# A change to a kernel

A Trainium2 kernel in raw Bass for eight cores. Each change is traced through the code before it is run; then its result is given, and at the end why.

## The inputs

From the reference program:

~~~python
D_MODEL = 1024
BATCH = 2
SEQ = 16384
DEPTH = 2
DEC_BATCH = 8
DEC_SEQ = 16
PAST_LEN = 1024
CHUNK = 64
WINDOW = 128
N_WIN_CHUNKS = WINDOW // CHUNK
HEAD_DIM = 64
N_Q_HEADS = 8
N_KV_HEADS = 2
GROUP = N_Q_HEADS // N_KV_HEADS
ATTN_WIDTH = N_Q_HEADS * HEAD_DIM
KV_WIDTH = N_KV_HEADS * HEAD_DIM
POOL_WINDOWS = (2, 4, 8, 16)
N_POOL_GROUPS = 4
POOL_WIDTH = 512
POOL_GROUP_DIM = POOL_WIDTH // N_POOL_GROUPS
POOL_MAXW = max(POOL_WINDOWS)
POOL_HIST = POOL_MAXW - 1
N_BRANCHES = 2
IN_WIDTH = ATTN_WIDTH + 2 * KV_WIDTH + POOL_WIDTH + N_BRANCHES * D_MODEL
D_FF = 2816
CONV_WIDTH = 3
CONV_HIST = CONV_WIDTH - 1
EPS = 1e-6
NEG_INF = -1e30
kernel_name = "hybrid_streaming_swa_pool_convffn_step"
def setup_inputs(seed: int = 0) -> dict:
    key = jax.random.key(seed)
    ks = jax.random.split(key, 24)
    def nrm(k, shape, scale):
        return jax.random.normal(k, shape, jnp.float32) * scale
    return {
        'x_prompt': nrm(ks[0], (BATCH, SEQ, D_MODEL), 1.0),
        'x_sample': nrm(ks[1], (DEC_BATCH, DEC_SEQ, D_MODEL), 1.0),
        'cache_k': nrm(ks[2], (DEPTH, DEC_BATCH, WINDOW, N_KV_HEADS, HEAD_DIM), 1.0),
        'cache_v': nrm(ks[3], (DEPTH, DEC_BATCH, WINDOW, N_KV_HEADS, HEAD_DIM), 1.0),
        'state_pool': nrm(ks[4], (DEPTH, DEC_BATCH, POOL_HIST, POOL_WIDTH), 1.0),
        'state_conv': nrm(ks[5], (DEPTH, DEC_BATCH, CONV_HIST, 2 * D_FF), 1.0),
        'norm_mix': 1.0 + nrm(ks[6], (DEPTH, D_MODEL), 0.05),
        'w_in': nrm(ks[7], (DEPTH, D_MODEL, IN_WIDTH), D_MODEL ** -0.5),
        'q_norm': 1.0 + nrm(ks[8], (DEPTH, HEAD_DIM), 0.05),
        'k_norm': 1.0 + nrm(ks[9], (DEPTH, HEAD_DIM), 0.05),
        'sinks': nrm(ks[10], (DEPTH, N_Q_HEADS), 1.0),
        'w_pool': nrm(ks[11], (DEPTH, N_POOL_GROUPS, POOL_GROUP_DIM, POOL_GROUP_DIM), POOL_GROUP_DIM ** -0.5),
        'pool_scale': 1.0 + nrm(ks[12], (DEPTH, POOL_WIDTH), 0.05),
        'w_br_attn': nrm(ks[13], (DEPTH, ATTN_WIDTH, D_MODEL), ATTN_WIDTH ** -0.5),
        'w_br_pool': nrm(ks[14], (DEPTH, POOL_WIDTH, D_MODEL), POOL_WIDTH ** -0.5),
        'gate_bias': nrm(ks[15], (DEPTH, N_BRANCHES, D_MODEL), 0.01),
        'w_out': nrm(ks[16], (DEPTH, D_MODEL, D_MODEL), D_MODEL ** -0.5),
        'norm_ffn': 1.0 + nrm(ks[17], (DEPTH, D_MODEL), 0.05),
        'w_up': nrm(ks[18], (DEPTH, D_MODEL, 2 * D_FF), D_MODEL ** -0.5),
        'conv_w': nrm(ks[19], (DEPTH, CONV_WIDTH, 2 * D_FF), CONV_WIDTH ** -0.5),
        'conv_b': nrm(ks[20], (DEPTH, 2 * D_FF), 0.01),
        'w_down': nrm(ks[21], (DEPTH, D_FF, D_MODEL), D_FF ** -0.5),
    }
~~~

## The kernel

This version passes the check below. Parts that the changes do not touch are left out, as marked.

~~~python
from contextlib import ExitStack
import numpy as np
import concourse.bass as bass
import concourse.mybir as mybir
from concourse.bass_utils import run_bass_kernel_spmd
F32 = mybir.dt.float32
BF16 = mybir.dt.bfloat16
ACTF = mybir.ActivationFunctionType
ALU = mybir.AluOpType
NCORES = 8
D = 1024
KT = 8
OWN = 4096
HALO = 384
TS = 16
TP = HALO + OWN
TT = TP + TS
# ... lines 18 to 22 left out
NXS = 4
# ... lines 24 to 26 left out
class _Op:
    __slots__ = ("eng", "fn", "reads", "writes", "kind", "stream", "is_output", "eidx", "sidx",
                 "waits", "signal", "sig", "K", "epoch", "gidx", "chain", "alias",
                 "preds", "after", "succ", "left", "cost", "table", "size", "shared", "start", "end")
class _Probe:
# ... lines 32 to 34 left out
        self.ins = ()
        self.kw = {}
    def _take(self, what, kw, *names):
        self.what, self.out, self.ins, self.kw = what, kw["out"], [kw[n] for n in names if n in kw], kw
# ... lines 39 to 54 left out
    def dma_start(self, **kw):
        self._take("dma", kw, "in_")
    def memset(self, out, value):
        self._take("memset", {"out": out})
def _free(ap):
# ... lines 60 to 66 stand in the diff
    n = _free(p.out)
    op.table, op.size, op.shared = None, 0, False
    psum = any(r[0:2] == "ps" and r[2:].isdigit() for r in op.reads)
    if op.kind == "dma":
        op.size = max(int(np.prod(x.shape)) * (4 if x.dtype == F32 else 2) for x in (p.out, p.ins[0]))
        return 600.0 if op.eng == "pool" else 50.0
    if op.eng == "pe":
        if p.what == "transpose":
            return 56.0
        n = _free(p.ins[1])
# ... lines 77 to 83 stand in the diff
    if op.eng == "dve":
        op.shared = len(p.ins) == 2 and not psum
        if p.what == "tensor_copy" and p.ins[0].dtype == BF16:
            return n * 0.5 + 160
        return n / 0.96 + 165
    op.shared = True
    return n * (2.2 if p.what == "tensor_tensor" else 1.0) + 100
class Sched:
    ENGS = ["pe", "act", "dve", "pool", "sp"]
    def __init__(self, nc, es, nsem=4):
# ... lines 94 to 105 left out
        self.over = {}
# ... lines 107 to 119 left out
        o.chain = None
        self.ops.append(o)
        return o
    def dma(self, eng, fn, reads=(), writes=(), stream=None, is_output=False, chain=None):
        o = self.op(eng, fn, reads, writes)
        o.chain = chain
        o.kind = "dma"
        o.stream = stream
        o.is_output = is_output
        if stream not in self.stream_sem:
            self.stream_sem[stream] = self.es.enter_context(self.nc.semaphore(f"dsem_{stream}"))
            self.stream_cnt[stream] = 0
        o.sidx = self.stream_cnt[stream]
        self.stream_cnt[stream] += 1
        if is_output:
            self.out_streams.add(stream)
        return o
    def _edges(self):
# ... lines 138 to 140 left out
        for op in self.ops:
# ... lines 142 to 157 left out
            if op.kind == "dma":
# ... lines 159 to 163 left out
                while c is not None:
                    deps.pop(c, None)
                    c = c.chain
# ... lines 167 to 172 left out
    def arrange(self):
        self._edges()
        since = {e: [] for e in self.ENGS}
        for op in self.ops:
            op.cost = _estimate(op)
            op.succ = []
            op.after = [] if op.chain is None else [op.chain]
# ... lines 180 to 182 left out
            else:
                since[op.eng].append(op)
        for op in self.ops:
            op.left = len(op.preds) + len(op.after)
            for p in op.preds + op.after:
# ... lines 188 to 194 stand in the diff
            for p in op.preds:
                if p.kind != "dma" and p.eng == "pe" and op.eng == "pe":
                    t = max(t, p.start + p.cost)
                else:
                    t = max(t, p.end + (TO_PE if op.eng == "pe" else TO_OTHER))
# ... lines 200 to 205 stand in the diff
        order = []
        while len(order) < len(self.ops):
            t, e = min((max(free[e], min(x[0] for x in pend[e])), i) for i, e in enumerate(self.ENGS) if pend[e])
            e = self.ENGS[e]
            pick = min((x for x in pend[e] if x[0] <= t), key=lambda x: x[1])
            pend[e].remove(pick)
            op = pick[2]
            if op.table is not None and op.table != table:
                t += TABLE
                table = op.table
            op.start = t
            if op.shared:
                t = max(t, lock["pool" if e == "dve" else "dve"])
                lock[e] = t + op.cost
# ... lines 220 to 227 stand in the diff
                if q.left == 0:
                    released(q)
        self.ops = sorted(order, key=lambda o: (o.start, o.gidx))
    def _analyze(self):
# ... lines 232 to 236 left out
        for op in self.ops:
            deps = {}
            for r in op.reads:
                w = last_writer.get(r)
                if w is not None:
                    deps[w] = "raw"
                if r.startswith("ps"):
                    for rd in readers.get(r, ()):
                        if rd.eng != op.eng and rd not in deps:
                            deps[rd] = "rar"
            for wr in op.writes:
                w = last_writer.get(wr)
                if w is not None and w not in deps:
                    deps[w] = "waw"
                for rd in readers.get(wr, ()):
# ... lines 252 to 278 left out
            for Dp, t in deps.items():
# ... lines 280 to 289 left out
                cur = need.get(key)
# ... lines 291 to 304 left out
        for e in self.ENGS:
            for op in eng_ops[e]:
                if op.kind == "dma":
                    op.sig = (self.stream_sem[op.stream], 16 * (op.sidx + 1), 16)
                elif op.signal:
                    sem = self.eng_sems[e][op.epoch % self.nsem]
                    c = cnt.get(id(sem), 0) + 1
# ... lines 312 to 314 left out
    def emit(self):
# ... lines 316 to 318 left out
        def run(eh, name):
            for op in eng_ops[name]:
                for Dp in op.waits:
                    eh.wait_ge(Dp.sig[0], Dp.sig[1])
                ins = op.fn(eh)
                if op.sig is not None:
                    ins.then_inc(op.sig[0], op.sig[2])
# ... lines 326 to 328 left out
        with nc.Block() as block:
            @block.tensor
            def _(e):
                run(e, "pe")
            @block.scalar
            def _(e):
                run(e, "act")
            @block.vector
            def _(e):
                run(e, "dve")
            @block.gpsimd
            def _(e):
                run(e, "pool")
            @block.sync
            def _(e):
                run(e, "sp")
class Banks:
# ... lines 346 to 349 left out
        self.busy = set()
    def get(self):
        free = [b for b in range(self.n) if b not in self.busy]
        b = min(free, key=lambda x: self.rel[x])
        self.busy.add(b)
        return b
# ... lines 356 to 362 left out
    def put(self, *bs):
        for b in bs:
            self.clock += 1
            self.busy.discard(b)
            self.rel[b] = self.clock
# ... lines 368 to 373 left out
def build_nc():
    nc = bass.Bass("TRN2", target_bir_lowering=False)
    def din(name, shape, dt=F32):
        return nc.dram_tensor(name, list(shape), dt, kind="ExternalInput").ap()
    def dout(name, shape, dt=F32):
        return nc.dram_tensor(name, list(shape), dt, kind="ExternalOutput").ap()
# ... lines 380 to 404 left out
    xm = [nc.dram_tensor(f"xm{l}", [KT, 128, TT], F32, kind="Internal").ap() for l in range(2)]
    x1 = nc.dram_tensor("x1", [KT, 128, TT], F32, kind="Internal").ap()
    wb = nc.dram_tensor("wb", [2 * NU, 128, 4096], BF16, kind="Internal").ap()
    es = ExitStack()
    with es:
        S = Sched(nc, es)
        PB = Banks()
# ... lines 412 to 414 left out
        def alloc(name, shape, dt, phase="c"):
            n = int(np.prod(shape[1:])) * (4 if dt == F32 else 2)
# ... lines 417 to 419 left out
            t = nc.alloc_sbuf_tensor_at(name, list(shape), dt, offset=off)
            return t, off
        def sb(name, shape, dt):
            return alloc(name, shape, dt)[0]
        pv = sb("pv", [128, 2 * PVL], F32)
        hgb = sb("hgb", [128, 32], F32)
        esink = sb("esink", [128, 16], F32)
        epst = sb("epst", [128, 1], F32)
        hvt = sb("hvt", [128, 1], F32)
        invc = sb("invc_s", [128, 4, 16], F32)
        bones = sb("bones_s", [128, 128], BF16)
        ones = sb("ones_s", [128, 128], BF16)
        ident = sb("ident_s", [128, 128], BF16)
# ... lines 433 to 438 stand in the diff
        place["f"] = U0
        offs = {}
        def su(phase, name, shape, dt, res=None):
            t, off = alloc(name, shape, dt, phase)
            offs[name] = (phase, off)
            if res is None:
                res = [(name, 0, int(np.prod(shape[1:])) * (4 if dt == F32 else 2))]
            for (r, lo, hi) in res:
                S.region(r, off + lo, off + hi, phase)
            return t
# ... lines 449 to 467 left out
        def rows(name, n, size):
            return [(f"{name}{j}", j * size, (j + 1) * size) for j in range(n)]
        def over(name, base, delta, shape, dt, phase, res):
            off = offs[base][1] + delta
            t = nc.alloc_sbuf_tensor_at(name, list(shape), dt, offset=off)
            for (r, lo, hi) in res:
                S.region(r, off + lo, off + hi, phase)
            return t
        xn1 = su("m", "xn1", [128, KT, 512], BF16, rows("xn1_", KT, 1024))
        xn = [xn0, xn1]
# ... lines 478 to 484 stand in the diff
        Vw = [su("m", f"Vw{i}", [128, 4, 2, 66], BF16, rows(f"Vw{i}_", 4, 264)) for i in range(2)]
        pinb = [su("m", f"pinb{i}", [128, 528], F32, [(f"pinb{i}h", 0, 64), (f"pinb{i}", 64, 2112)]) for i in range(3)]
        win = [su("m", f"win{i}", [128, 528], F32) for i in range(2)]
        atok = [su("m", f"atok{i}", [128, 512], BF16) for i in range(2)]
        atok32 = over("atok32", "atok0", 0, [128, 512], F32, "b", [("atok32", 0, 2048)])
# ... lines 490 to 492 left out
        srt = [over(f"srt{i}", f"tg0{i}", 0, [128, 512], F32, "b", [(f"srt{i}", 0, 2048)]) for i in range(2)]
        sq = [over(f"sq{i}", f"tg1{i}", 0, [128, 512], BF16, "b", [(f"sq{i}", 0, 1024)]) for i in range(2)]
# ... lines 495 to 499 left out
        kg0 = su("m", "kg0", [128, HALO + TS], BF16)
        Vg0 = su("m", "Vg0", [128, 3, 2, 66], BF16, rows("Vg0_", 3, 264))
        Vsam = su("m", "Vsam", [128, 2, 66], BF16)
        o32 = su("m", "o32", [128, 128], F32)
        kn32s = su("m", "kn32s", [128, TS], F32)
        pss = su("m", "pss", [128, 4, 16], F32)
        phist = su("m", "phist", [128, 4, 16], F32, rows("ph", 4, 64))
        kn32p = su("m", "kn32p", [128, 128], F32)
        xnS = su("m", "xnS", [128, KT, 18], BF16, rows("xnS_", KT, 36))
        qS = su("m", "qS", [128, 4, 18], BF16)
        aTS = su("m", "aTS", [128, 4, 18], BF16)
# ... lines 511 to 518 stand in the diff
        xE = over("xE", "mixT", 4096, [128, KT, NE], BF16, "e", rows("xE_", KT, 2 * NE))
        dE = over("dE", "kn32p", 0, [128, 4, NE], BF16, "e", rows("dE", 4, 2 * NE))
        pS0, wS00, wS01 = [over(n, "tg01", 512 * i, [128, 4, 32], F32, "s", [(n, 0, 512)]) for i, n in enumerate(("pS0", "wS00", "wS01"))]
        wS0 = [wS00, wS01]
        q1 = over("q1", "w_out1", 0, [128, 4, 512], BF16, "s", rows("q1_", 4, 1024))
        onesf = over("onesf", "tg00", 0, [128, 128], F32, "s", [("onesf", 0, 512)])
        XG = 272
        xg0 = over("xg0", "mixT", 8192 - KT * XG * 2, [128, KT, XG], BF16, "g", rows("xg0_", KT, XG * 2))
        assert place["f"] <= offs["mixT"][1] + 8192 - KT * XG * 2, place
        psb = es.enter_context(nc.psum_tensor("psb", [128, 8, 512], F32))
        def pr(*bs):
            return [f"ps{b}" for b in bs]
# ... lines 531 to 534 left out
        def mm(out, lhsT, rhs, start, stop, reads, writes):
            S.op("pe", lambda e: e.matmul(out=out, lhsT=lhsT, rhs=rhs, start=start, stop=stop), reads=reads, writes=writes)
        def act(out, in_, func, reads, writes, **kw):
            S.op("act", lambda e: e.activation(out=out, in_=in_, func=func, **kw), reads=reads, writes=writes)
        def tt(eng, out, a, b, op, reads, writes):
            S.op(eng, lambda e: e.tensor_tensor(out=out, in0=a, in1=b, op=op), reads=reads, writes=writes)
        def stt(out, a, s, b, op0, op1, reads, writes):
            S.op("dve", lambda e: e.scalar_tensor_tensor(out=out, in0=a, scalar=s, in1=b, op0=op0, op1=op1),
                 reads=reads, writes=writes)
        def copy(eng, out, in_, reads, writes):
            S.op(eng, lambda e: e.tensor_copy(out=out, in_=in_), reads=reads, writes=writes)
        def dma(out, in_, reads, writes, stream, is_output=False, eng="sp", chain=None):
            return S.dma(eng, lambda e: e.dma_start(out=out, in_=in_), reads=reads, writes=writes, stream=stream,
                         is_output=is_output, chain=chain)
# ... lines 549 to 551 left out
        def load_first(n, after=()):
            i = UIDX[n]
            sz = UNITS[i][1]
            st = f"wf{wseq['n'] % NWS}"
            wseq["n"] += 1
            h = sz // 2
            c = dma(wt[n][:, 0:h], wun[i, :, 0:h], list(after), wres(n), st, eng="pool")
            dma(wt[n][:, h:sz], wun[i, :, h:sz], [], wres(n), st, eng="pool", chain=c)
        def load_w(l, *ns):
            for n in ns:
                i = l * NU + UIDX[n]
                sz = UNITS[UIDX[n]][1]
                st = f"w{wseq['n'] % NWS}"
                wseq["n"] += 1
                dma(wt[n][:, 0:sz], wb[i, :, 0:sz], [f"wb{i}"], wres(n), st, eng="act")
# ... lines 567 to 573 left out
        xst = {"n": 0}
        def xload(src, src_res, pair, segs, zero=None):
# ... lines 576 to 578 left out
            for (a, b, t) in segs:
                c = dma(xs[i][:, :, a:b], src[2 * pair:2 * pair + 2, :, t:t + b - a].rearrange("k p t -> p k t"),
                        src_res(pair, t, b - a), [f"xs{i}"], f"xs{i}", chain=c)
            if zero is not None:
                S.op("pool", lambda e: e.memset(xs[i][:, :, zero[0]:zero[1]], 0.0), writes=[f"xs{i}"])
# ... lines 584 to 586 left out
        chunks = {"xm0": [], "xm1": [], "x1": []}
        def res_of(nm):
            def f(pair, t, n):
                out = []
                for (lo, hi, tag) in chunks[nm]:
                    if t < hi and lo < t + n:
                        out.append(f"{nm}_{tag}_{pair}")
                assert out
                return out
            return f
        class NormJob:
            def __init__(self, src, src_res, segs, dst, dres, l, ni, zero=None, lead0=0, keep=None):
                self.keep = keep
                self.src, self.src_res, self.segs, self.dst, self.dres = src, src_res, segs, dst, dres
                self.l, self.ni, self.zero, self.lead0 = l, ni, zero, lead0
# ... lines 602 to 608 stand in the diff
                    A, B = self.A, self.B
                    if packed is not None:
                        src = packed[p, :, :, A:B]
                    else:
                        (a, b, c), = self.segs
                        src = self.src[2 * p:2 * p + 2, :, c:c + b - a].rearrange("k p t -> p k t")
                    dma(t[:, 2 * p:2 * p + 2, A:B], src, list(after), [f"{nm}{p}"], f"{nm}{p}")
                    return
# ... lines 617 to 650 stand in the diff
                    bk = self.bk
                else:
                    bk = PB.get()
                    mm(psb[:, bk, A:B], ones[:, :], nhl[:, 0, A:B], True, False, ["nh", "ones"], pr(bk))
                    mm(psb[:, bk, A:B], ones[:, :], nhl[:, 1, A:B], False, True, ["nl", "ones"], pr(bk))
                self.bk = bk
                act(psb[:, bk, A:B], psb[:, bk, A:B], ACTF.Ln, pr(bk) + ["epst"], pr(bk), bias=epst[:, 0:1], scale=1.0)
                act(psb[:, bk, A:B], psb[:, bk, A:B], ACTF.Exp, pr(bk), pr(bk), scale=-0.5)
            def scale(self, p):
                A, B = self.A, self.B
                if self.keep is not None:
                    X, o, xr = self.keep[0], 2 * p, f"{self.keep[1]}{p}"
                else:
                    i = self.slot[p]
                    X, o, xr = xs[i], 0, f"xs{i}"
                if p == 0 and self.lead0:
                    S.op("dve", lambda e: e.memset(self.dst[:, :, 0:self.lead0], 0.0), writes=[f"{self.dres}_{k}" for k in range(KT)])
                for h in range(2):
                    k = 2 * p + h
                    stt(self.dst[:, k, A:B], X[:, o + h, A:B], pvc(self.l, OFF_G[self.ni] + k, 1), psb[:, self.bk, A:B], ALU.mult, ALU.mult,
                        [xr, "pv"] + pr(self.bk), [f"{self.dres}_{k}"])
                if p == 3:
                    PB.put(self.bk)
            def loads(self):
                for p in range(4):
                    self.load(p)
# ... lines 677 to 690 left out
        def mixer_groups(l):
            gs = []
# ... lines 693 to 767 left out
        def qk_job(l, G, w, wr, c, a, gain_off, dests):
            bk = PB.get()
            X, xr = G.X
# ... lines 771 to 781 left out
        def b_keys(l, G):
# ... lines 783 to 788 left out
            qk_job(l, G, wv("kv", 8), "w_kv", 0, 0, OFF_GK, kd)
        def b_values(l, G, lo=0, hi=9):
            X, xr = G.X
            vb, vr = G.kv[2:4]
            vt = [(c, 128, vb[:, t, :, 0:64], f"{vr}{t}", t) for t, c in enumerate(G.tiles)]
            if G.samp is not None:
                vt.append((G.samp, TS, Vsam[0:TS, :, 0:64], "Vsam", None))
            for (c, n, dst, rn, t) in vt[lo:hi]:
                v_tile(X, xr, c, n, dst, rn, vs_o[l, 128 - TS:128, :] if t is None else vo_o[l] if G.last and t == 3 else None)
        def b_pool(l, G, j):
            X, xr = G.X
            wp = wv("pin", 8)
            P0 = 0 if G.own else G.C0 - 16
            bk = PB.get()
            for k in range(KT):
                mm(psb[:, bk, P0:G.N], wp[:, k, j * 128:(j + 1) * 128], X[:, k, P0:G.N], k == 0, k == KT - 1, ["w_pin", f"{xr}_{k}"], pr(bk))
            r = pst["n"] % 3
            pst["n"] += 1
            pb, ph = f"pinb{r}", f"pinb{r}h"
            en = ast["eng"]
            if G.own:
                act(pinb[r][:, 16:528], psb[:, bk, 0:512], ACTF.Copy, pr(bk), [pb])
                copy(en, pinb[r][:, 0:16], phist[:, j, :], [f"ph{j}"], [ph])
                n = 512
# ... lines 813 to 823 stand in the diff
            for i in range(4):
                d, lo = 1 << i, (2 << i) - 1
                dst, dr = wS0[i % 2], f"wS0{i % 2}"
                tt("dve", dst[:, i:4, lo:32], cur[:, i:4, lo:32], cur[:, i:4, lo - d:32 - d], ALU.add, [cr], [dr])
                stt(G.eD[0][:, i, G.samp - G.off:G.samp - G.off + TS], dst[:, i, 16:32], 1.0 / (2 << i), pS0[:, i, 16:32], ALU.mult,
                    ALU.subtract, [dr, "pS0"], [G.eD[1][i]])
                cur, cr = dst, dr
        def b_query(l, G, j):
            qk_job(l, G, wv("q", 8), "w_q", j, G.C0, OFF_GQ, [(G.C0, G.N, G.q[0][:, j, G.C0:G.N], G.q[1][j])])
        def b_stores(l, G):
            if G.samp is not None:
# ... lines 835 to 839 left out
        def stage_B(l, G, fill=()):
            fill = list(fill)
            def filler():
                if fill:
                    for s in fill.pop(0):
# ... lines 845 to 868 left out
        def stage_B_small(l, G):
            X, xr = G.X
            wkv, wq, wp = wv("kv", 8), wv("q", 8), wv("pin", 8)
            C0, N, P0 = G.C0, G.N, G.C0 - 16
# ... lines 873 to 890 left out
            cur, cr = pS, pn
            for i in range(4):
                d, lo = 1 << i, (2 << i) - 1
                dst, dr = wS[i % 2], f"win{i % 2}"
                tt("pool", dst[:, i:4, lo:W], cur[:, i:4, lo:W], cur[:, i:4, lo - d:W - d], ALU.add, cr, [dr])
                cur, cr = dst, [dr]
# ... lines 897 to 908 left out
            act(sq[s][:, 0:4 * nq], psb[:, bk, 0:4 * nq], ACTF.Square, pr(bk), [f"sq{s}"])
# ... lines 910 to 912 left out
            for t, c in enumerate(G.tiles):
                v_tile(X, xr, c, 128, Vg0[:, t, :, 0:64], f"Vg0_{t}", None)
            v_tile(X, xr, G.samp, TS, Vsam[0:TS, :, 0:64], "Vsam", vs_o[l, 128 - TS:128, :])
            qk_flush()
            copy("dve", xnS[:, :, :], X[:, :, C0:N], [f"{xr}_{k}" for k in range(KT)], [f"xnS_{k}" for k in range(KT)])
        def window(G, j, r, n, col, bk, b0):
            w = 2 << j
            ds = [1 << s for s in range(j + 1)]
            cur, cr = pinb[r], f"pinb{r}"
            rd = [cr, cr + "h"]
            for i, d in enumerate(ds):
                lo = 16 - sum(ds[i + 1:])
                dst, dr = win[i % 2], f"win{i % 2}"
                tt(ast["eng"], dst[:, lo:16 + n], cur[:, lo:16 + n], cur[:, lo - d:16 + n - d], ALU.add, rd, [dr])
                cur, cr = dst, dr
                rd = [cr]
# ... lines 929 to 940 stand in the diff
            pi = ast["n"] % 2
            a["pi"] = pi
            a["ab"] = ast["n"] % 2
            ast["n"] += 1
            for X, ((kx, kr), nk) in enumerate(((a["kp"], 128), (a["kc"], a["nkc"]))):
                b = PB.pair()
                for g in range(2):
                    mm(psb[0:nk, b + g, 0:4 * n].rearrange("p (h q) -> p h q", h=4), kx[g * 64:(g + 1) * 64, 0:nk],
                       G.q[0][g * 64:(g + 1) * 64, 0:4, col - G.qo:col - G.qo + n], True, True, [kr] + G.q[1], pr(b + g))
                act(psb[0:nk, b:b + 2, 0:4 * n], psb[0:nk, b:b + 2, 0:4 * n], ACTF.Exp, pr(b, b + 1), pr(b, b + 1), scale=0.125)
                tt("dve", PT[pi][0:nk, X, 0:8 * n].rearrange("p (g h q) -> p g h q", g=2, h=4),
                   psb[0:nk, b:b + 2, 0:4 * n].rearrange("p g (h q) -> p g h q", h=4),
                   expAB[X][0:nk, :, q0:q0 + n].rearrange("p (g h) q -> p g h q", g=2), ALU.mult,
                   pr(b, b + 1) + [f"exp{X}"], [f"PT{pi}_{X}"])
                PB.put(b, b + 1)
        def att_PV(l, G, a):
# ... lines 957 to 960 left out
            b = PB.pair()
# ... lines 962 to 976 left out
        def att_T(l, G, a):
            n, col, ab = a["n"], a["col"], a["ab"]
# ... lines 979 to 985 left out
        def att_steps(l, *Gs):
            A = [(G, a) for G in Gs for a in G.att]
# ... lines 988 to 999 left out
        def stage_E(l, G, m):
            C0, N = G.C0, G.N
            X, xr = G.eX
# ... lines 1003 to 1011 left out
            for a in range(2):
                b = PB.get()
                bG.append(b)
                for k in range(KT):
                    mm(psb[:, b, C0:N], wg[:, k, a * 256 + mi * 128:a * 256 + (mi + 1) * 128], X[:, k, C0 - O:N - O], k == 0, k == KT - 1,
                       [wgr, f"{xr}_{k}"], pr(b))
            for a in (1, 0):
                b = PB.get()
                bY.insert(0, b)
                for k in range(4):
                    mm(psb[:, b, C0:N], wbr[a][:, k, m * 128:(m + 1) * 128], src[a][0][:, k, C0 - O:N - O], k == 0, k == 3,
                       src[a][1] + (["w_bra"] if a == 0 else [f"w_brp{k}"]), pr(b))
            for a in range(2):
                act(tg[a][r][:, C0:N], psb[:, bG[a], C0:N], ACTF.Tanh, pr(bG[a]) + ["hgb"], [f"tg{a}{r}"],
                    bias=hgb[:, l * 16 + a * 8 + m:l * 16 + a * 8 + m + 1], scale=0.5)
            stt(psb[:, bY[1], C0:N], tg[1][r][:, C0:N], 1.0, psb[:, bY[1], C0:N], ALU.add, ALU.mult, pr(bY[1]) + [f"tg1{r}"], pr(bY[1]))
            stt(tg[0][r][:, C0:N], tg[0][r][:, C0:N], 1.0, psb[:, bY[0], C0:N], ALU.add, ALU.mult, pr(bY[0]) + [f"tg0{r}"], [f"tg0{r}"])
            tt("dve", G.eM[0][:, m, C0 - O:N - O], tg[0][r][:, C0:N], psb[:, bY[1], C0:N], ALU.add, [f"tg0{r}"] + pr(bY[1]), [f"{G.eM[1]}{m}"])
            PB.put(*bG, *bY)
        def out_mm(w, wr, c, src, sres, ks, K, bk, C0, N, O=0):
            for k in ks:
                mm(psb[:, bk, C0:N], w(k)[:, c * 128:(c + 1) * 128], src[:, k, C0 - O:N - O], k == 0, k == K - 1, [wr(k), f"{sres}{k}"], pr(bk))
        def stage_F(l, G):
# ... lines 1035 to 1043 stand in the diff
                parts = (range(0, 7), range(7, 8)) if h == 0 else (range(0, 8),)
                for ks in parts:
                    for c in range(4):
# ... lines 1047 to 1052 stand in the diff
                    PB.put(bks[c])
                    if hh == 1:
                        d = None
                        for (a, b, t) in G.rsegs:
                            d = dma(xm[l][2 * p:2 * p + 2, :, t:t + b - a].rearrange("k p t -> p k t"), xs[i][:, :, a:b],
                                [f"xs{i}"], [f"xm{l}_{G.i}_{p}"], f"xs{i}", True, chain=d)
            for (a, b, t) in G.rsegs:
                chunks[f"xm{l}"].append((t, t + b - a, f"{G.i}"))
        def ffn_groups(l):
            first = 192 if l == 0 else HALO
            total = TP - first + TS + 2
            n = -(-total // NFG)
            n += n % 2
            gs = []
            t = first
            for i in range(NFG):
# ... lines 1069 to 1071 left out
                g.samp = i == 0
                g.last = i == NFG - 1
                g.n = min(n - (TS + 2 if g.samp else 0), TP - t)
                g.NN = g.n + (TS + 2 if g.samp else 0)
# ... lines 1076 to 1134 left out
        def ffn_down(l, g, before_batch, extra=None):
# ... lines 1136 to 1138 left out
            def rload(p):
                slots[p] = xload(xm[l], res_of(f"xm{l}"), p, g.osegs)
            w = lambda k: wt[f"dn{k // 4}"][:, (k % 4) * 1024:(k % 4 + 1) * 1024]
            wr = lambda k: f"w_dn{k // 4}"
            for h in range(2):
                bks = [PB.get() for _ in range(4)]
# ... lines 1145 to 1166 left out
                for c in range(4):
                    p, hh = h * 2 + c // 2, c % 2
                    i = slots[p]
                    cuts = []
                    if l == 0 and g.t0 < HALO:
                        nh = min(HALO - g.t0, g.n)
# ... lines 1173 to 1199 left out
        def mix_norm(l, G, keep=None):
            src, sr = (xT, res_none) if l == 0 else (x1, res_of("x1"))
            return NormJob(src, sr, G.nsegs, G.X[0], G.X[1], l, 0, lead0=G.lead0, keep=keep)
        def fold_pool(l, g):
            br = wv("brp", 4)
            bks = [PB.get(), PB.get()]
# ... lines 1206 to 1215 left out
        nj1 = mix_norm(0, mg[0][1], keep=(xst1, "xst1_", None))
        wraw = [(atok32[:, :], "atok32"), (atok32[:, :], "atok32")]
        def tables(l, after=()):
# ... lines 1219 to 1231 left out
        def pool_map(l):
            for g in range(4):
                S.op("dve", lambda e, l=l, g=g: e.tensor_scalar(out=wpt[l][:, g * 128:(g + 1) * 128], in0=wraw[l][0][:, g * 128:(g + 1) * 128],
                                                                scalar1=pvc(l, OFF_PS + g, 1), scalar2=None, op0=ALU.mult),
                     reads=[wraw[l][1], "pv"], writes=[f"wpt{l}"])
        G0, G1, G2 = mg[0][0:3]
        nj2 = mix_norm(0, G2)
# ... lines 1239 to 1244 stand in the diff
        for (t, r, v) in ((onesf, "onesf", 1.0 / D), (epst, "epst", EPS), (ones, "ones", 1.0 / D), (bones, "bones", 0.0)):
# ... lines 1246 to 1256 stand in the diff
            load_first(n)
        for p in range(4):
            nj0.stat(p)
        nj0.root()
# ... lines 1261 to 1263 left out
        copy("dve", pS0[:, :, 0:16], sph[:, :, :], ["sph"], ["pS0"])
        for j in range(4):
            b_pool(0, G0, 3 - j)
        for p in range(4):
            nj1.stat(p)
        nj2.loads()
        copy("dve", xE[:, :, :], xn0[:, :, G0.C0:G0.N], [f"xn0_{k}" for k in range(KT)], [f"xE_{k}" for k in range(KT)])
        nj1.root()
        nj1.scales()
# ... lines 1273 to 1276 left out
        for l in range(2):
            act(esink[:, l * 8:(l + 1) * 8], pvc(l, OFF_SK, 8), ACTF.Exp, ["pv"], ["esink"])
            S.op("dve", lambda e, l=l: e.tensor_scalar(out=hgb[:, l * 16:(l + 1) * 16], in0=pvc(l, OFF_GB, 16), scalar1=0.5, scalar2=None,
                                                       op0=ALU.mult), reads=["pv"], writes=["hgb"])
# ... lines 1281 to 1284 left out
        for j in range(4):
            b_pool(0, G1, 3 - j)
            b_query(0, G1, j)
            nj2.stat(j)
            if j > 0:
# ... lines 1290 to 1296 stand in the diff
        for l in range(2):
            dma(vs_o[l, 0:128 - TS, :], cv_d[l, TS:128].rearrange("s g d -> s (g d)"), [], [], "misc_out", True)
            dma(kcp_o[l], cktm_d[l, TS:128, :], [], [], "misc_out", True)
        FFN_AFTER = {0: ["up2"], 1: ["up3"], 2: ["up4"], 3: ["up5"]}
        MIX_AFTER = {i: [n] for i, (n, _) in enumerate(MIX_UNITS)}
# ... lines 1302 to 1304 left out
        for l in range(2):
            S.epoch += 1
            gs, fs = mg[l], fg[l]
            if l == 0:
                nj2.root()
                nj2.scales()
                stage_B(0, G2, steps0[0:5])
                load_first("out1")
                for g in range(4):
                    fold_pool(0, g)
                for st in steps0[5]:
                    st()
                assert len(steps0) == 6
# ... lines 1318 to 1323 stand in the diff
                stage_B(1, gs[1], att_steps(1, gs[0]))
                stage_B(1, gs[2], merged(att_steps(1, gs[1]), folds))
                i0 = 1
            for i in range(i0, len(gs)):
                G = gs[i]
                S.epoch += 1
                Gs = [G] if not (l == 1 and i == 1) else [G, gs[0]]
                nxt = gs[i + 1] if i + 1 < len(gs) else None
                if l == 0 and i == 0:
                    job = None
                elif i + 2 < len(gs):
                    job = mix_norm(l, gs[i + 2])
                elif i + 1 == len(gs):
                    job = ffn_norm(l, fs[0])
                else:
                    job = None
                steps = att_steps(l, nxt) if nxt is not None and not (l == 0 and i == 0) else []
                if nxt is None:
                    load_w(l, "up0", "up1")
                if job is not None:
                    job.loads()
                for m in range(KT):
# ... lines 1346 to 1350 left out
                    if m in (1, 3, 5) and i > 0 and nxt is not None:
                        cast_next()
                    if job is not None:
                        if 1 <= m <= 4:
# ... lines 1355 to 1373 stand in the diff
            for i, g in enumerate(fs):
                S.epoch += 1
                end = g.last and l == 0
                first = None
                if i + 1 < NFG:
                    job = ffn_norm(l, fs[i + 1])
                elif l == 0:
                    first, job = mix_norm(1, mg[1][0]), mix_norm(1, mg[1][1])
# ... lines 1382 to 1389 stand in the diff
                        if j == 0:
                            first.loads()
                        if 1 <= j <= 4:
# ... lines 1393 to 1399 stand in the diff
                    if job is not None:
                        if j == 9:
                            job.loads()
                        if j in (11, 13, 15, 17):
                            job.stat((j - 11) // 2)
                        if j == 18:
                            job.stat_end()
# ... lines 1407 to 1414 stand in the diff
                        job.scales()
                ffn_down(l, g, before, mix_norm(1, mg[1][2]) if end else None)
        assert not castq
        S.emit()
    return nc
def _fm(a, k):
    C = a.shape[1]
    return np.ascontiguousarray(a.reshape(k, 128, C).transpose(1, 0, 2)).reshape(128, k * C)
def _pack_units(w_in, w_br_attn, w_br_pool, w_out, w_up, w_down):
    out = np.zeros((2 * NU, 128, 4096), np.float32)
    def put(l, n, a):
        out[l * NU + UIDX[n], :, 0:a.shape[1]] = a
    for l in range(2):
        wi = w_in[l]
        put(l, "kv", _fm(wi[:, 512:768], 8))
        q = wi[:, 0:512].reshape(1024, 2, 4, 64).transpose(0, 2, 1, 3).reshape(1024, 512)
        put(l, "q", _fm(q, 8))
        put(l, "pin", _fm(wi[:, 768:1280], 8))
        for mp in range(4):
            g0 = wi[:, 1280 + mp * 256: 1280 + (mp + 1) * 256]
            g1 = wi[:, 2304 + mp * 256: 2304 + (mp + 1) * 256]
            put(l, f"eg{mp}", _fm(np.concatenate([g0, g1], axis=1), 8))
        put(l, "bra", _fm(w_br_attn[l], 4))
# ... lines 1438 to 1444 left out
        for i in range(6):
            rows = w_down[l][i * 512:(i + 1) * 512]
# ... lines 1447 to 1482 left out
def kernel(x_prompt, x_sample, cache_k, cache_v, state_pool, state_conv,
# ... lines 1484 to 1491 left out
    B = x_prompt.shape[0]
# ... lines 1493 to 1544 left out
~~~

## The check

Each version is built for the chip and then run in the instruction-level simulator with its race detector on. The run must end, and the outputs must be finite and agree with the reference within bounds. A version can fail by a data race, a semaphore race, a deadlock, NaN or inf, wrong values, a read of memory that it has not written, or a refusal by the build. The simulator fills memory that was never written with NaN and refuses most reads of bytes that still belong to an earlier tile.

## Change 1, to the kernel above

~~~diff
--- before.py
+++ after.py
@@ -60,7 +60,7 @@
     return int(np.prod(ap.shape[1:]))
 TABLE_OF = {ACTF.Gelu: "gelu", ACTF.Tanh: "tanh", ACTF.Ln: "log", ACTF.Exp: "log"}
 TO_PE, TO_OTHER, DRAIN, TABLE = 144, 100, 160, 1280
-DMA_START, DMA_END, DMA_RATE = 1400, 600, 300.0
+DMA_START, DMA_END, DMA_RATE = 1400, 600, 280.0
 def _estimate(op):
     p = _Probe()
     op.fn(p)
@@ -77,7 +77,7 @@
         if p.ins[1].dtype == F32:
             return n * 4 / 2.4
         c = max(n / 2.4 + 2.5, 25.0)
-        return c / 2 if p.ins[0].shape[0] == 64 and n >= 256 else c
+        return c * 0.76 if p.ins[0].shape[0] == 64 and n >= 256 else c
     if op.eng == "act":
         op.table = TABLE_OF.get(p.kw["func"])
         return n * 0.835 + (260 if psum and "bias" in p.kw else 165)
@@ -188,7 +188,7 @@
                 p.succ.append(op)
         free = {e: 0.0 for e in self.ENGS}
         pend = {e: [] for e in self.ENGS}
-        table, served = None, 0.0
+        table, busy = None, {}
         lock = {"dve": 0.0, "pool": 0.0}
         def released(op):
             t = 0.0
@@ -200,6 +200,15 @@
             for p in op.after:
                 t = max(t, p.start + p.cost)
             pend[op.eng].append((t, op.gidx, op))
+        def serve(queue, t, size):
+            t = max(t + DMA_START, busy.get(queue, 0.0))
+            ends = sorted(u for q, u in busy.items() if q != queue and u > t)
+            left = float(size)
+            while ends and t + left * (1 + len(ends)) / DMA_RATE > ends[0]:
+                left -= (ends[0] - t) * DMA_RATE / (1 + len(ends))
+                t = ends.pop(0)
+            busy[queue] = t + left * (1 + len(ends)) / DMA_RATE
+            return busy[queue] + DMA_END
         for op in self.ops:
             if op.left == 0:
                 released(op)
@@ -220,8 +229,7 @@
             free[e] = t + op.cost
             op.end = t + op.cost + (DRAIN if e == "pe" else 0)
             if op.kind == "dma":
-                served = max(free[e] + DMA_START, served) + op.size / DMA_RATE
-                op.end = served + DMA_END
+                op.end = serve(e, free[e], op.size)
             order.append(op)
             for q in op.succ:
                 q.left -= 1
@@ -433,6 +441,7 @@
         hists = [sb(f"hists{l}", [128, NCH, 2], F32) for l in range(2)]
         xs = [sb(f"xsl{i}", [128, 2, 512], F32) for i in range(NXS)]
         nhl = sb("nhl", [128, 2, 512], BF16)
+        sqx = [sb(f"sqx{i}", [128, 512], F32) for i in range(3)]
         xn0 = sb("xn0", [128, KT, 512], BF16)
         U0 = place["c"]
         place["m"] = U0
@@ -478,7 +487,6 @@
         qT = su("m", "qT", [128, 4, 512], BF16, rows("qT", 4, 1024))
         dT1 = su("m", "dT1", [128, 4, 512], BF16, rows("dT1_", 4, 1024))
         aT = [su("m", f"aT{i}", [128, 4, 512], BF16) for i in range(2)]
-        su("m", "spare", [128, 2048], F32)
         PT = [su("m", f"PT{i}", [128, 2, 1024], BF16, rows(f"PT{i}_", 2, 2048)) for i in range(2)]
         dT = [su("m", "dT0", [128, 4, 512], BF16, rows("dT0_", 4, 1024)), dT1]
         kT = [su("m", f"kT{i}", [128, 512], BF16) for i in range(2)]
@@ -511,8 +519,10 @@
         dTS = su("m", "dTS", [128, 4, 18], BF16, rows("dTS", 4, 36))
         mixS = su("m", "mixS", [128, KT, 18], BF16, rows("mixS", KT, 36))
         su("m", "padE", [128, 64], BF16)
+        resS = su("m", "resS", [128, KT, 18], F32, rows("resS", 4, 144))
+        su("m", "padF", [128, 1952], BF16)
         mixT = su("m", "mixT", [128, KT, 512], BF16, rows("mixT", KT, 1024))
-        xst0 = over("xst0", "spare", 0, [128, KT, HALO + TS], F32, "s", rows("xst0_", 4, 8 * (HALO + TS)))
+        xst0 = over("xst0", "padE", 0, [128, KT, HALO + TS], F32, "s", rows("xst0_", 4, 8 * (HALO + TS)))
         xst1 = over("xst1", "qT", 0, [128, KT, 512], F32, "s", rows("xst1_", 4, 4096))
         NE = 194 + TS
         mixE = over("mixE", "mixT", 0, [128, KT, NE], BF16, "e", rows("mixE", KT, 2 * NE))
@@ -602,7 +612,6 @@
                 self.A = min(s[0] for s in segs)
                 self.B = max(s[1] for s in segs)
                 self.slot = {}
-                self.acc = None
             def load(self, p, after=()):
                 if self.keep is not None:
                     t, nm, packed = self.keep
@@ -617,34 +626,30 @@
                 self.slot[p] = xload(self.src, self.src_res, p, self.segs, self.zero)
             def stat(self, p):
                 A, B = self.A, self.B
-                if self.keep is not None:
-                    X, xr = self.keep[0], f"{self.keep[1]}{p}"
-                    i = xst["n"] % NXS
-                    xst["n"] += 1
-                    if self.keep[2] is None:
-                        act(xs[i][:, :, A:B], X[:, 2 * p:2 * p + 2, A:B], ACTF.Square, [xr], [f"xs{i}"])
+                for h in range(2):
+                    k = 2 * p + h
+                    if self.keep is not None:
+                        X, xr, b = self.keep[0][:, k, A:B], f"{self.keep[1]}{p}", k % 3
                     else:
-                        act(xs[i][:, 0, A:B], X[:, 2 * p, A:B], ACTF.Square, [xr], [f"xs{i}"])
-                        tt("dve", xs[i][:, 1, A:B], X[:, 2 * p + 1, A:B], X[:, 2 * p + 1, A:B], ALU.mult, [xr, f"xs{i}"], [f"xs{i}"])
-                    if p == 0:
+                        i = self.slot[p]
+                        X, xr, b = xs[i][:, h, A:B], f"xs{i}", 0 if k == 0 else 1 + k % 2
+                    if self.keep is not None and self.keep[2] is not None and h == 1:
+                        tt("dve", sqx[b][:, A:B], X, X, ALU.mult, [xr], [f"sqx{b}"])
+                    else:
+                        act(sqx[b][:, A:B], X, ACTF.Square, [xr], [f"sqx{b}"])
+                    if self.keep is None:
+                        if k > 0:
+                            tt("pool", sqx[0][:, A:B], sqx[0][:, A:B], sqx[b][:, A:B], ALU.add, ["sqx0", f"sqx{b}"], ["sqx0"])
+                        continue
+                    if k == 0:
                         self.bk = PB.get()
-                    for h in range(2):
-                        mm(psb[:, self.bk, A:B], onesf[:, :], xs[i][:, h, A:B], p == 0 and h == 0, p == 3 and h == 1,
-                           ["onesf", f"xs{i}"], pr(self.bk))
-                    return
-                i = self.slot[p]
-                act(xs[i][:, :, A:B], xs[i][:, :, A:B], ACTF.Square, [f"xs{i}"], [f"xs{i}"])
-                if p > 0:
-                    a = self.acc
-                    tt("pool", xs[i][:, :, A:B], xs[a][:, :, A:B], xs[i][:, :, A:B], ALU.add, [f"xs{a}", f"xs{i}"], [f"xs{i}"])
-                self.acc = i
+                    mm(psb[:, self.bk, A:B], onesf[:, :], sqx[b][:, A:B], k == 0, k == KT - 1, ["onesf", f"sqx{b}"], pr(self.bk))
             def stat_end(self):
                 if self.keep is not None:
                     return
-                A, B, a = self.A, self.B, self.acc
-                tt("pool", xs[a][:, 0, A:B], xs[a][:, 0, A:B], xs[a][:, 1, A:B], ALU.add, [f"xs{a}"], [f"xs{a}"])
-                copy("pool", nhl[:, 0, A:B], xs[a][:, 0, A:B], [f"xs{a}"], ["nh"])
-                tt("pool", nhl[:, 1, A:B], xs[a][:, 0, A:B], nhl[:, 0, A:B], ALU.subtract, [f"xs{a}", "nh"], ["nl"])
+                A, B = self.A, self.B
+                copy("pool", nhl[:, 0, A:B], sqx[0][:, A:B], ["sqx0"], ["nh"])
+                tt("pool", nhl[:, 1, A:B], sqx[0][:, A:B], nhl[:, 0, A:B], ALU.subtract, ["sqx0", "nh"], ["nl"])
             def root(self):
                 A, B = self.A, self.B
                 if self.keep is not None:
@@ -813,11 +818,14 @@
             else:
                 n = G.PE - G.C0
                 act(pinb[r][:, 0:16 + n], psb[:, bk, P0:G.PE], ACTF.Copy, pr(bk), [pb, ph])
+            if G.i < 3 and G.samp is None:
+                PB.put(bk)
             window(G, j, r, n, G.C0, bk, 0 if G.own else G.C0)
             copy(en, phist[:, j, :], pinb[r][:, n:n + 16], [pb, ph], [f"ph{j}"])
             if G.samp is not None:
                 act(pS0[:, j, 16:32], psb[:, bk, G.samp:G.samp + TS], ACTF.Copy, pr(bk), ["pS0"])
-            PB.put(bk)
+            if not (G.i < 3 and G.samp is None):
+                PB.put(bk)
         def b_pool_sample(G):
             copy("dve", pss[:, :, :], pS0[:, :, 16:32], ["pS0"], ["pss"])
             cur, cr = pS0, "pS0"
@@ -929,12 +937,13 @@
             dr = G.eD[1][j]
             col = col - G.off
             c0 = 0
+            flat = G.i < 3 and G.samp is None
             if G.own and G.i == 1:
                 tt("dve", cur[:, 16:32], cur[:, 16:32], invc[:, j, :], ALU.mult, [cr, "invc"], [cr])
-                tt("dve", G.eD[0][:, j, col:col + 16], cur[:, 16:32], psb[:, bk, b0:b0 + 16], ALU.subtract, [cr] + pr(bk), [dr])
+                tt("dve", G.eD[0][:, j, col:col + 16], cur[:, 16:32], pinb[r][:, 16:32], ALU.subtract, [cr, f"pinb{r}"], [dr])
                 c0 = 16
-            stt(G.eD[0][:, j, col + c0:col + n], cur[:, 16 + c0:16 + n], 1.0 / w, psb[:, bk, b0 + c0:b0 + n], ALU.mult, ALU.subtract,
-                [cr] + pr(bk), [dr])
+            stt(G.eD[0][:, j, col + c0:col + n], cur[:, 16 + c0:16 + n], 1.0 / w, pinb[r][:, 16 + c0:16 + n] if flat else psb[:, bk, b0 + c0:b0 + n], ALU.mult, ALU.subtract,
+                [cr] + ([f"pinb{r}"] if flat else pr(bk)), [dr])
         ast = {"n": 0, "eng": "pool"}
         def att_S(l, G, a):
             n, col, q0 = a["n"], a["col"], a["q0"]
@@ -1035,9 +1044,11 @@
             C0, N = G.C0, G.N
             src, sr = (xT, res_none) if l == 0 else (x1, res_of("x1"))
             slots = {}
+            own = l == 1 and not G.own
             def rload(p):
                 slots[p] = xload(src, sr, p, G.rsegs)
-            rload(0); rload(1); rload(2); rload(3)
+            if not own:
+                rload(0); rload(1); rload(2); rload(3)
             for h in range(2):
                 w = wv(f"out{h}", 8)
                 bks = [PB.get() for _ in range(4)]
@@ -1047,6 +1058,16 @@
                         out_mm(lambda k: w[:, k, :], lambda k: f"w_out{h}", c, G.eM[0], G.eM[1], ks, KT, bks[c], C0, N, G.off)
                 for c in range(4):
                     p, hh = h * 2 + c // 2, c % 2
+                    if own:
+                        stt(resS[:, 2 * p + hh, :], psb[:, bks[c], C0:N], 0.5, resS[:, 2 * p + hh, :], ALU.mult, ALU.add,
+                            pr(bks[c]) + [f"resS{p}"], [f"resS{p}"])
+                        PB.put(bks[c])
+                        if hh == 1:
+                            d = None
+                            for (a, b, t) in G.rsegs:
+                                d = dma(xm[l][2 * p:2 * p + 2, :, t:t + b - a].rearrange("k p t -> p k t"),
+                                        resS[:, 2 * p:2 * p + 2, a - C0:b - C0], [f"resS{p}"], [f"xm{l}_{G.i}_{p}"], f"resS{p}", True, chain=d)
+                        continue
                     i = slots[p]
                     stt(xs[i][:, hh, C0:N], psb[:, bks[c], C0:N], 0.5, xs[i][:, hh, C0:N], ALU.mult, ALU.add,
                         pr(bks[c]) + [f"xs{i}"], [f"xs{i}"])
@@ -1239,6 +1260,7 @@
         ast["eng"] = "dve"
         nj0.loads()
         dma(pv[:], pvec, [], ["pv"], "c0")
+        nj1.loads()
         dma(hvt[:], hv_d, [], ["hvt"], "c1")
         dma(invc[:], invc_d, [], ["invc"], "c4")
         dma(sph[:], sph_d[0], [], ["sph"], "c5")
@@ -1246,11 +1268,9 @@
             S.op("dve", lambda e, t=t, v=v: e.memset(t[:], v), writes=[r])
         for h in range(2):
             S.op("dve", lambda e, h=h: e.memset(bones[h * 64:(h + 1) * 64, h * 64:(h + 1) * 64], 1.0 / 64), writes=["bones"])
-        load_first("kv", ["xst0_1"])
+        load_first("kv")
         load_first("pin")
         load_first("q")
-        for p in range(4):
-            nj1.load(p, ["w_kv"])
         dma(ident[:], ident_d, [], ["ident"], "c_ident", eng="pool")
         tables(0, ["w_pin"])
         for n in ("brp", "bra", "eg0", "eg1", "eg2", "eg3", "out0"):
@@ -1290,7 +1310,6 @@
                 for st in steps0.pop(0):
                     st()
         nj2.stat_end()
-        nj2.loads()
         b_stores(0, G0)
         for l in range(2):
             dma(hists[l][:], scT_d[l], [], [f"hists{l}"], "c5")
@@ -1318,6 +1337,11 @@
                 i0 = 0
             else:
                 tables(1)
+                for p in range(4):
+                    d = None
+                    for (a, b, t) in gs[0].rsegs:
+                        d = dma(resS[:, 2 * p:2 * p + 2, a - gs[0].C0:b - gs[0].C0], x1[2 * p:2 * p + 2, :, t:t + b - a].rearrange("k p t -> p k t"),
+                                res_of("x1")(p, t, b - a), [f"resS{p}"], f"resS{p}", chain=d)
                 stage_B_small(1, gs[0])
                 pool_map(1)
                 folds = [[]] + [[lambda g=g: fold_pool(1, g)] for g in range(4)]
@@ -1355,19 +1379,13 @@
                             job.stat(m - 1)
                         if m == 5:
                             job.stat_end()
-                        if m == 6:
-                            job.loads()
                     if nxt is None and m % 2 == 1:
                         load_w(l, *FFN_AFTER[m // 2])
-                if nxt is None:
-                    load_w(l, "up6", "up7")
                 if job is not None:
                     job.root()
                     job.scales()
                 for g in Gs:
                     stage_F(l, g)
-                if nxt is None:
-                    load_w(l, "up8", "up9", "up10")
                 if i + 2 < len(gs) and not (l == 0 and i == 0):
                     stage_B(l, gs[i + 2])
             ffn_corr(l)
@@ -1382,8 +1400,10 @@
                 else:
                     job = None
                 def mid(j):
-                    if i == 0 and j % 2 == 0 and j < 12:
-                        load_w(l, f"dn{j // 2}")
+                    if i == 0 and j % 2 == 0 and j < 10:
+                        load_w(l, f"up{6 + j // 2}")
+                    if i == 0 and j % 2 == 0 and j >= 10:
+                        load_w(l, f"dn{j // 2 - 5}")
                     if l == 0 and 0 < i < 8 and j in (2, 6, 10):
                         cast_next()
                     if first is not None:
@@ -1393,7 +1413,6 @@
                             first.stat(j - 1)
                         if j == 5:
                             first.stat_end()
-                            first.loads()
                         if j == 7:
                             first.root()
                             first.scales()
@@ -1407,8 +1426,6 @@
                     if end and j % 2 == 1:
                         load_w(1, *MIX_AFTER[j // 2])
                 ffn_up(l, g, mid)
-                if job is not None:
-                    job.loads()
                 def before():
                     if job is not None:
                         job.root()
~~~

### Trace

1. The diff, hunk by hunk.
   - `DMA_RATE`, the matmul factor and `serve`: only cost estimates, hence issue order.
   - `sqx`: three common-phase fp32 tiles, 2048 B each.
   - `spare` (8192 B) goes; `resS` (576 B) and `padF` (3904 B) come in; `xst0` moves to `padE`.
   - `NormJob`: `acc` goes and squares land in `sqx`.
   - `b_pool`/`window`: for `G.i < 3` without samples the bank is freed early and `pinb` is the operand.
   - `stage_F`: the small layer 1 group uses `resS` instead of `xs`.
   - Startup: `nj1.loads()` moves up, and the `after` of `kv` goes.
   - Every second `loads()` of a job is removed.
   - `up6` to `up10` and `dn*` load later.

2. `serve`. Can it break the order? It returns only `op.end`. For another queue's end u, `left` falls by the bytes moved until u, and the loop pops one end per trip, so it terminates. `released` still takes a successor only when `q.left == 0`, and its time is at least the predecessor's end. The final sort by `(o.start, o.gidx)` therefore stays topological, and `_analyze` derives the waits from it. A poor estimate costs time only.

3. Layout. `xst0` is 8·400·4 = 12800 B. From `padE`: 128 + 576 + 3904 + 8192 = 12800 B, ending exactly at the end of `mixT`. Each of its four rows is 3200 B, two k of 1600 B. The common area grows 6144 B and the "m" part before `mixT` changes by -8192 + 4480 = -3712 B, so `mixT` moves up 2432 B. The assertion `place["f"] <= offs["mixT"][1] + 8192 - KT * XG * 2` loses 3712 B of slack. The allocator and the "f" tiles are left out, so neither this nor the total can be formed.

4. Aliases of the new `xst0`. `xst1` is 16384 B over `qT`, `dT1` and the two `aT` (4096 each), which ended exactly where `spare` began, so it never reached `spare` and does not now reach `PT`. `xE` and `mixE` lie in `mixT` and now share bytes with `xst0`. `dE` is 4·210·2 = 1680 B from `kn32p`; the tiles before `padE` sum to 1520 B unrounded, so its last row can share bytes with `xst0_0`. Does a write of `dE3` or `xE` overtake the scale of `nj0`? All are registered through `S.region` under different phases, and `xE` is copied from `xn0`, the result of that scale. The overlap code itself is not printed; its contract is the one that `xst1` over `qT` already uses. `resS` is first used in layer 1.

5. `stat` with `keep`. k = 0..7 gives b = 0,1,2,0,1,2,0,1. The square writes `sqx{b}`, the matmul reads `["onesf", f"sqx{b}"]`, start at k = 0 and stop at k = 7. At k = 3 the square names `sqx0` as written, so it waits for the matmul of k = 0. The packed job squares odd k on VectorE from two SBUF inputs at partition 0, which is legal.

6. `stat` without `keep`. k = 0 writes `sqx0`; k = 1 uses b = 2, k = 2 b = 1, k = 7 b = 2. Each `tt("pool", ...)` names `sqx0` and `sqx{b}`. `stat_end` splits `sqx[0]` into high and low parts. Can two jobs mix their sums in `sqx0`? `first` has its `stat_end` at j = 5 and `job` starts at j = 11; `nj1` finishes its stats before `nj2.stat(0)`. In the mixer loop there is one job. The calls for `extra` in `ffn_down` are left out.

7. The removed reloads. Squares were made in place, so `xs` had to be read again; now `xs` keeps x. The question is whether anything takes an `xs` slot between `loads()` and `scales()`, since four slots rotate.
   - Mixer: `job.loads()`, eight `stage_E`, `job.root()`, `job.scales()`, then `stage_F` with its four `rload`. `stage_E` shows no `xload`.
   - `cast_next()` at m = 1 stands before `job.stat(0)`; had it taken a slot, the passing version's `stat(0)` would already have read foreign data.
   - FFN: loads at j = 9, after the scales of `first` at j = 7; stats at 11, 13, 15, 17; scales in `before`. The old reload also took all four slots before `ffn_down`, so the distance from there on is unchanged. Stretches of `ffn_up` are unseen, though its printed hook names no `xs`.
   - `nj2`: loaded after the stats of `nj1`, scaled before the first `stage_F`. The stats of `nj1` no longer turn `xst`.
   If hidden lines load `extra` twice, that is harmless.

8. Early bank release. Own group: `pinb` columns 16:528 hold PSUM columns 0:512, and b0 = 0, so `pinb[r][:, 16 + c0:16 + n]` equals `psb[:, bk, c0:n]`. For group 1, `invc` covers 16:32 and `c0 = 16` takes the rest. The window additions write `win`, so `pinb` is intact. With `PB.put(bk)` before the window, a new user of the bank waits for the `act` copy, which names `pr(bk)`. The rotation of three is guarded by `f"pinb{r}"` in both reads. A group outside `flat` keeps its late put; exactly one put runs in either case.

9. `resS`. Loaded at the start of layer 1 with `res_of("x1")`, after all x1 chunks are appended. `xnS` is a copy of `X[:, :, C0:N]` with 18 columns, so N - C0 = 18 and the `stt` shapes agree; one PSUM and one SBUF input are legal. Do the loads fill all 18 columns? `rsegs` is not printed. The same segments are what is stored to `xm1`, which needs the two halo columns and 16 samples, so a gap is not suggested. Load segments chain on stream `resS{p}`; a wait for the last one's cumulative count needs every increment of the earlier one too, and by the Trainium skill's DMA page only the full count means that all data landed. The store waits for the `stt` that waited for the load, so load and store are not in flight together.

10. Startup. `nj1.loads()` writes `xst1_0` to `xst1_3` before anything uses `qT` or `aT`. Dropping `["xst0_1"]` and `["w_kv"]` removes pacing only; those loads read DRAM inputs and write their own tiles.

11. Weights. Mid at j = 0, 2, 4, 6, 8 loads up6 to up10. Eleven units for 22 steps put the first use of up6 near j = 12 and of up10 near 20. dn0 to dn5 load at j = 10 to 20, before `ffn_down`. Later loads relax the order against `out0`/`out1`, and the cast copies in `wb` are no younger. Does `ffn_corr(l)`, which runs before the loop, need up6 to up10? Its body is left out; the name and `hists` suggest a convolution correction, but no printed line settles it.

12. Weighing. No printed line leads to a failure. The riskiest new access is `scale` reading `xs` long after `loads()`; the order scales, then `rload`, closes it in the mixer. What remains open is unseen, such as the space slack, `ffn_corr`, and `rsegs`. The byte-exact end of `xst0` speaks for a computed layout. The forecast is a pass.

Verdict before the run: it passes the check (chance of passing: 80 in 100).

### Result

The version passed the check. It also gave the right result on a Trainium2 chip.

## Why change 1 passed

A near version failed with a data race:

~~~text
RaceCondition: Single-core race (core 0)
WRITE(xst1_157) without proper synchronization with prior op WRITE(xst0_156) that updates dsem_xst0_0 to 16, but this WRITE only waited on dsem_xst0_0 >= 0. Both are SDMA packets (numbered per (queue, engine) ring, over the whole run, in the order their producers registered them): prior is packets on HWDGE queue of SP (qSPDynamicHW) engines 0,1,2,3,4,5,6,7,8,9,10,11,12,13,14,15 (#0 on engine 0); current is packets on HWDGE queue of SP (qSPDynamicHW) engines 0,1,2,3,4,5,6,7,8,9,10,11,12,13,14,15 (#7 on engine 0): same ring (engine 0), but no packet from #0 up to (not including) #7 carries DMB o [cut]
[cut]
~~~

From that version to this one:

~~~diff
--- before.py
+++ after.py
@@ -523,5 +523,5 @@
         su("m", "padF", [128, 1952], BF16)
         mixT = su("m", "mixT", [128, KT, 512], BF16, rows("mixT", KT, 1024))
-        xst0 = over("xst0", "aT0", 0, [128, KT, HALO + TS], F32, "s", rows("xst0_", 4, 8 * (HALO + TS)))
+        xst0 = over("xst0", "padE", 0, [128, KT, HALO + TS], F32, "s", rows("xst0_", 4, 8 * (HALO + TS)))
         xst1 = over("xst1", "qT", 0, [128, KT, 512], F32, "s", rows("xst1_", 4, 4096))
         NE = 194 + TS
~~~

The easiest place to break is the startup: `nj0.loads()` and the moved `nj1.loads()` have only the small `pv` load between them, so the loads of both jobs can be in flight together. `xst0` and `xst1` are both registered under phase "s". They stay correct because their bytes are disjoint. `xst1` covers 4·4096 = 16384 B from `qT`, which is exactly `qT`, `dT1`, `aT0` and `aT1`. `over("xst0", "padE", ...)` takes 128 + 576 + 3904 + 8192 = 12800 B up to the end of `mixT`.

The near version put `xst0` on `aT0`, 8192 B into `xst1`. Its first 8192 B then lay under `xst1_2` and `xst1_3`. The message reports a write into `xst1` that waited only on `dsem_xst0_0 >= 0`, that is, not at all. By the bytes, row `xst0_0` lies inside `xst1_2`, so that is the likely row; the message does not name it. The body of `S.region` is left out; that it makes no dependency between two tiles of one phase is likely.

The deciding rule is in the message and in the Trainium skill's DMA page: two DMAs on one queue that write the same bytes are not ordered without a wait for the first one's completion. The near version on a chip: not run.

The trace in hindsight. One sentence of step 2 is false: `released` does not always wait for the predecessor's end. For two `pe` ops, and for ops in `op.after`, it takes `p.start + p.cost`, which lies before `p.end` for a matmul (by `DRAIN`) and for a DMA. The order stays topological all the same, because that time is still later than the predecessor's start. Steps 3 and 4 decided it: the 12800 B sum, and `xst1` ending where `spare` began, which keeps the two tiles apart. Neither step said that both tiles share phase "s" and load together, and step 10 checked the early `nj1` loads only against `qT` and `aT`. Step 12 named the `xs` lifetime as the riskiest access, while the near run broke at the placement of `xst0`. Steps 3, 4, 6, 7, 9 and 11 left points on unprinted lines: the allocator, the overlap code, `extra`, parts of `ffn_up`, `rsegs` and `ffn_corr`. The result settles that the space suffices and that none of the others breaks this run.

To carry over. When a load is moved earlier or an overlay tile is moved, add up its byte range against every tile of the same phase that is live then, because here two loads on one queue had no wait between them.
